# A change to a kernel

A Trainium2 kernel in raw Bass. Each change is traced through the code before it is run; then its result is given, and at the end why.

## The inputs

From the reference program:

~~~python
D_MODEL = 1024
BATCH = 1
SEQ = 1024
DEPTH = 1
DEC_BATCH = 8
DEC_SEQ = 8
PAST_LEN = 1024
PAGE_SIZE = 128
HG_HEADS = 4
HG_DK = 128
HG_DV = 128
HG_KW = HG_HEADS * HG_DK
HG_WIDTH = HG_HEADS * HG_DV
HG_CHUNK = 32
FOX_HEADS = 8
FOX_DH = 64
FOX_WIDTH = FOX_HEADS * FOX_DH
Q_BLOCK = 128
D_FF = 4 * D_MODEL
N_BRANCH = 2
N_MOD = 6
RMS_EPS = 1e-6
SPLIT_SIZES = (HG_KW, HG_KW, HG_WIDTH, HG_WIDTH, FOX_WIDTH, FOX_WIDTH, FOX_WIDTH, FOX_HEADS, N_BRANCH * D_MODEL)
IN_COLS = sum(SPLIT_SIZES)
SPLIT_IDX = [int(i) for i in np.cumsum(SPLIT_SIZES)[:-1]]
kernel_name = "hybrid_hgrn2_fox_adaln_step"
_drawn_inputs = setup_inputs
def setup_inputs(seed: int = 0) -> dict:
    key = jax.random.key(seed)
    ks = jax.random.split(key, 32)
    f32 = jnp.float32
    def nrm(k, shape, scale):
        return jax.random.normal(k, shape, f32) * scale
    n_pages = PAST_LEN // PAGE_SIZE
    n_used = DEC_BATCH * n_pages
    n_phys = n_used + max(1, n_used // 4)
    page_table = jax.random.permutation(ks[0], n_phys)[:n_used].reshape(DEC_BATCH, n_pages).astype(jnp.int32)
    return {
        'x_prompt': nrm(ks[1], (BATCH, SEQ, D_MODEL), 1.0),
        'x_sample': nrm(ks[2], (DEC_BATCH, DEC_SEQ, D_MODEL), 1.0),
        'c_prompt': nrm(ks[3], (BATCH, D_MODEL), 1.0),
        'c_sample': nrm(ks[4], (DEC_BATCH, D_MODEL), 1.0),
        'cache_k': nrm(ks[5], (DEPTH, n_phys, PAGE_SIZE, FOX_HEADS, FOX_DH), 1.0),
        'cache_v': nrm(ks[6], (DEPTH, n_phys, PAGE_SIZE, FOX_HEADS, FOX_DH), 1.0),
        'cache_logf': jax.nn.log_sigmoid(2.0 + nrm(ks[7], (DEPTH, n_phys, PAGE_SIZE, FOX_HEADS), 1.0)),
        'state_hgrn': nrm(ks[8], (DEPTH, DEC_BATCH, HG_HEADS, HG_DK, HG_DV), 0.5),
        'page_table': page_table,
        'ada_w': nrm(ks[9], (DEPTH, D_MODEL, N_MOD * D_MODEL), 0.5 * D_MODEL ** -0.5),
        'ada_b': nrm(ks[10], (DEPTH, N_MOD * D_MODEL), 0.02),
        'norm_mix_pre': 1.0 + nrm(ks[11], (DEPTH, D_MODEL), 0.02),
        'norm_mix_post': 1.0 + nrm(ks[12], (DEPTH, D_MODEL), 0.02),
        'norm_mlp_pre': 1.0 + nrm(ks[13], (DEPTH, D_MODEL), 0.02),
        'norm_mlp_post': 1.0 + nrm(ks[14], (DEPTH, D_MODEL), 0.02),
        'w_in': nrm(ks[15], (DEPTH, D_MODEL, IN_COLS), D_MODEL ** -0.5),
        'hgrn_lower_bounds': nrm(ks[16], (DEPTH + 1, HG_KW), 0.1),
        'hgrn_onorm': 1.0 + nrm(ks[17], (DEPTH, HG_DV), 0.02),
        'fox_b_f': 2.0 + nrm(ks[18], (DEPTH, FOX_HEADS), 0.1),
        'w_br_h': nrm(ks[19], (DEPTH, HG_WIDTH, D_MODEL), HG_WIDTH ** -0.5),
        'w_br_f': nrm(ks[20], (DEPTH, FOX_WIDTH, D_MODEL), FOX_WIDTH ** -0.5),
        'w_out': nrm(ks[21], (DEPTH, D_MODEL, D_MODEL), D_MODEL ** -0.5),
        'w_mlp_up': nrm(ks[22], (DEPTH, D_MODEL, D_FF), D_MODEL ** -0.5),
        'w_mlp_down': nrm(ks[23], (DEPTH, D_FF, D_MODEL), D_FF ** -0.5),
    }
def setup_inputs(seed=0):
    import zlib
    import numpy as np
    out = dict(_drawn_inputs(seed))
    spreads = {}
    factors = {'norm_mix_pre': 2.936,
     'norm_mix_post': 62.491,
     'norm_mlp_pre': 80.337,
     'norm_mlp_post': 113.319,
     'hgrn_onorm': 23.368,
     'cache_v': 2.953,
     'cache_logf': 64.0,
     'cache_k': 3.017}
    for name, (base, spread) in spreads.items():
        noise = np.random.default_rng([zlib.crc32(name.encode()), seed]).standard_normal(out[name].shape)
        drawn = base * np.exp(spread * noise) if base else spread * noise
        out[name] = __import__('jax').numpy.asarray(drawn.astype(out[name].dtype))
    for name, factor in factors.items():
        out[name] = (out[name] * factor).astype(out[name].dtype)
    return out
~~~

## The kernel

This version passes the check below. Parts that the changes do not touch are left out, as marked.

~~~python
from contextlib import ExitStack
import concourse.bass as bass
from concourse import mybir
F32 = mybir.dt.float32
F32R = mybir.dt.float32r
BF16 = mybir.dt.bfloat16
I32 = mybir.dt.int32
ALU = mybir.AluOpType
ACT = mybir.ActivationFunctionType
AX = mybir.AxisListType.X
P = 128
NEG = -1e30
EPS = 1e-6
HG_CHUNK = 32
def build_layer(nc, x_prompt, x_sample, c_prompt, c_sample, cache_k, cache_v, cache_logf, state_hgrn, page_table,
# ... lines 16 to 20 left out
    NB, LS, _ = x_sample.shape
    TS = NB * LS
    T = L + TS
    KD = D // P
    NT = L // P
# ... lines 26 to 38 left out
    HS = TS // 4
    NHB = FF // (8 * P)
# ... lines 41 to 72 left out
    with ExitStack() as ctx:
# ... lines 74 to 86 left out
        with nc.sbuf_tensor("x_cols", [P, KD, T], F32) as x_cols:
# ... lines 88 to 90 left out
        with nc.sbuf_tensor("key_room", [P, 8, 512], F32) as key_room:
# ... lines 92 to 116 left out
        stat = sb("stat", [P, NT + 1])
# ... lines 118 to 124 left out
        with nc.sbuf_tensor("mix", [P, G + HH, T], F32) as mix:
# ... lines 126 to 128 left out
        with nc.sbuf_tensor("work_r", [P, WORK], F32R) as work_r:
            pass
        work = sb("work", [P, WORK])
        def cut_r(at, n, rows=P):
# ... lines 133 to 145 left out
        psum = ctx.enter_context(nc.psum_tensor("psum", [P, 8 * 512], F32))
        def bank(i, a=0, b=512, rows=P):
# ... lines 148 to 160 left out
        x_landed = [sem(f"x_landed{i}") for i in range(NT // 2)]
# ... lines 162 to 193 left out
        y_ready, y_sq, y_rstd, x1_ready, x1_sq, x1_rstd, rows_calc, rows_tr, rows_stored, rows_landed = map(
            sem, ("y_ready", "y_sq", "y_rstd", "x1_ready", "x1_sq", "x1_rstd", "rows_calc", "rows_tr", "rows_stored",
                  "rows_landed"))
        x_stored = [sem(f"x_stored{i}") for i in range(3)]
        h2_scaled, h2_raw, h2_hi, pool_zeroed, hg_prep = map(
            sem, ("h2_scaled", "h2_raw", "h2_hi", "pool_zeroed", "hg_prep"))
        fin_scaled, fin_stored, fin_sample, fin_eps, merged_split = map(
            sem, ("fin_scaled", "fin_stored", "fin_sample", "fin_eps", "merged_split"))
        mw_landed = [sem(f"mw_landed{i}") for i in range(2)]
        mw_summed, mw_hi, mw_lo, prod_done, act_cp, fin_first, dve_read, y_added = map(
            sem, ("mw_summed", "mw_hi", "mw_lo", "prod_done", "act_cp", "fin_first", "dve_read", "y_added"))
# ... lines 205 to 210 left out
        def phase_end(eng, me, k, wait=True):
# ... lines 212 to 363 left out
        def tokens_of(v, s):
# ... lines 365 to 369 left out
            return v.rearrange(spread, c=H)[..., H - HS:H]
# ... lines 371 to 375 left out
        def merged_home(d):
            return merged_new[0].rearrange("p (j c) -> p j c", c=2 * P) if d == KD - 2 else \
                token_spread(x_cols[:, d, :])[:, :, 0:2 * P]
# ... lines 379 to 402 left out
        NQ = 16 * NHB
        NF = 5
# ... lines 405 to 417 left out
        assert len(JOBS) == NQ
        def up_count(g, b, p):
            return 16 * g + 4 * b + p
        STEPS = [4 if kind == "U" else 7 for kind, g, b, p in JOBS]
        FIRST = [sum(STEPS[0:q]) for q in range(NQ + 1)]
        PRODUCTS = [(q, i) for q in range(NQ) for i in range(STEPS[q])]
        DOWN_NO = [sum(kind == "D" for kind, g, b, p in JOBS[0:q]) for q in range(NQ + 1)]
        EVICTED = [(q, i) for q in range(NQ) for i in range(4 if JOBS[q][0] == "U" else 7)]
        FIRST_BANK = FIRST
        def block_end(e):
            return FIRST[JOBS.index(("D", e // 16, e // 4 % 4, 3)) + 1]
        def finished_in(q):
            if q and JOBS[q - 1][0] == "U" and q - 1 != LAST_UP and JOBS[q][0] == "U":
                return JOBS[q - 1]
            if q > 4 and JOBS[q - 1][0] == "D" and JOBS[q][0] == "U":
                return JOBS[q - 5]
            return None
        LAST_UP = max(q for q in range(NQ) if JOBS[q][0] == "U")
        def act_evictions(q):
            return 4 * (q - DOWN_NO[q]) + DOWN_NO[q]
        def job_bank(m):
            return bank((4, 5, 2, 3, 0, 1)[m % 6], 0, H)
        def weight_of(n):
            q, i = PRODUCTS[n]
            raw = mw_raw[q % 2]
            if JOBS[q][0] == "U":
                return raw[:, i // 2, 4 * (i % 2):4 * (i % 2) + 4, :]
            return (raw[:, 0, 0:4, :], w_sum[0], w_sum[1], raw[:, 0, 4:8, :], w_sum[2], w_sum[3], raw[:, 1, 4:8, :])[i]
        A_DONE = JOBS.index(("D", 0, NHB - 1, 3)) + 1
        FIN_AT = [FIRST[A_DONE] + 2 * f for f in range(NF)]
        LAST_BANKS = [(4, 5, 2, 3, 0, 1)[(FIRST[NQ] - 1 - back) % 6] for back in range(6)]
        LATE = sorted((0, 2, 4), key=lambda at: -min(LAST_BANKS.index(at), LAST_BANKS.index(at + 1)))
        FIN_BANK = [[6, 6, 6, 6, 6], [6, LATE[0], LATE[1], LATE[2], 6]]
        fin_tok = [[words(at, 1024, rows=P if f < 4 else 2 * HS)
                    for f, at in enumerate((U_AT[2], 23680, 23680 + 4 * H, 26632, 51688))],
                   [words(U_AT[0] + 1024 * f, 1024, rows=P if f < 4 else 2 * HS) for f in range(NF)]]
# ... lines 454 to 459 stand in the diff
        def fin_rows(f):
            return P if f < 4 else 2 * HS
        def fin_psum(g, f):
            at = 512 * FIN_BANK[g][f]
            return psum[0:fin_rows(f), at:at + 1024]
        def pt_column(e, kb):
            low = (e // 2 + 1) // 2
            return 2048 + P * kb if kb < low else 2560 + P * (kb - low)
        def score_span(a, gg):
            n = P * (a // 2 + 1)
            if a < 2 and gg == 1:
                return 1536 + 512 * a, n
            return 1024 * (a % 2) + (0 if n <= 512 else 512 - n // 2), n
        def by_batch(ap):
            return ap.rearrange("p (b l) -> p b l", l=LS)
        def per_batch(v, d):
            return v[:, d, 1:NC].unsqueeze(2).broadcast_to([P, NB, LS])
        block = ctx.enter_context(nc.Block())
        @block.sync
        def _(sp):
            sp.dma_start(c_rows[0:KD, :], c_prompt[0].rearrange("(k p) -> k p", p=P)).then_inc(c_landed, 16)
            sp.dma_start(c_rows[KD:NC * KD, :], c_sample.rearrange("b (k p) -> (b k) p", p=P)).then_inc(c_landed, 16)
            for t in range(0, NT, 2):
                sp.dma_start(xall[:, t, :], xp_v[:, t, :]).then_inc(x_landed[t // 2], 16)
# ... lines 484 to 544 left out
            def load_x(s):
                src = xs_v if ORDER[s] == NT else xp_v[:, ORDER[s], :]
                sp.dma_start(x_tok[s % 3][0:token_rows(s), :], src).then_inc(x_landed[s % 3], 16)
# ... lines 548 to 558 left out
            for d in range(KD - 2):
                if d >= 3:
                    sp.wait_ge(x_landed[d % 3], 32 + 16)
                sp.dma_start(merged_home(d), merged_dram[d].rearrange("p (j c) -> p j c", c=2 * P))\
                    .then_inc(x_landed[d % 3], 16)
# ... lines 564 to 571 left out
            for v in range(3):
                load_rows(v, rows_p[v], rows_s[v], rows_landed)
                load_out(5 + v)
            def load_weights(q):
                kind, g, b, p = JOBS[q]
                if q >= 2:
                    sp.wait_ge(mw_lo, FIRST[q - 1])
# ... lines 579 to 586 left out
            def load_post2(g):
                sp.dma_start(post2_p[g].rearrange("p (d x) -> p d x", x=P),
                             rows_of[0, 3].unsqueeze(0).broadcast_to([P, KD, P])).then_inc(rows_landed, 16)
                for i in range(NB // 2):
                    sp.dma_start(post2_s[g][LS * i:LS * i + LS, :].rearrange("p (d x) -> p d x", x=P),
                                 rows_of[1 + 4 * g + i, 3].unsqueeze(0).broadcast_to([LS, KD, P]))\
                        .then_inc(rows_landed, 16)
            sp.wait_ge(w_lo_ready, U_OUT + KD)
            load_weights(0)
            for s in range(NT + 1):
                r = token_rows(s)
                if s == NT:
                    sp.wait_ge(y_ready, NT + 1)
                    load_weights(1)
                sp.wait_ge(x1_ready, s + 1)
                sp.dma_start(yp_v[:, ORDER[s], :] if r == P else ys_v, x_tok[s % 3][0:r, :]).then_inc(x_stored[s % 3], 16)
                if s + 3 < NT + 1:
                    sp.wait_ge(x_stored[s % 3], 16 * (s // 3 + 1))
                    sp.wait_ge(h2_scaled, s + 1)
                    load_x(s + 3)
            for q in range(2, NQ):
                load_weights(q)
                if q == A_DONE + 1:
                    sp.wait_ge(rows_stored, 64 + 32)
                    sp.wait_ge(prod_done, FIRST[A_DONE])
                    load_post2(0)
            sp.wait_ge(mw_lo, FIRST[NQ - 1])
            load_post2(1)
            def rows_out(g, f):
                return yp_v[:, 4 * g + fin_tile_at(g, f), :] if f < 4 else ys_v[2 * HS * g:2 * HS * (g + 1), :]
            for i in range(3):
# ... lines 618 to 627 stand in the diff
            pool.drain()
            pool.affine_select(out=ident[:, :], in_=ident[:, :], compare_op=ALU.not_equal, fill=1.0, base=0,
                               pattern=[[-1, P]], channel_multiplier=1)
            pool.drain().then_inc(consts, 1)
            pool.memset(causal_neg[:, :], 0.0)
            pool.memset(ones[:, :], 1.0)
            pool.memset(tile_mask[:, :], 1.0)
            pool.memset(chunk_mask_s[:, :], 1.0)
            pool.memset(batch_mask[:, :], 1.0)
            pool.memset(new_neg_room[:, :], NEG)
            pool.memset(not_after[:, :, :], 1.0)
            pool.memset(pick_cols[:, :], 0.0)
            pool.memset(neg_pick_s[:, :], 0.0)
            pool.memset(half[:, :], -0.5)
            pool.drain()
            pool.affine_select(out=causal_neg[:, :], in_=causal_neg[:, :], compare_op=ALU.is_ge, fill=NEG, base=0,
                               pattern=[[-1, P]], channel_multiplier=1)
            def keep(ap, base, pattern, mul, fill):
                pool.affine_select(out=ap, in_=ap, compare_op=ALU.is_ge, fill=fill, base=base, pattern=pattern,
                                   channel_multiplier=mul)
            def chunks_only(ap, n, c):
                v = ap.rearrange("p (a b) -> p a b", b=c)
                keep(ap, 0, [[1, n]], -1, 0.0)
                pool.drain()
# ... lines 652 to 672 left out
            for first, last, step in ((0, 4, 2), (4, NT + 1, 5)):
                pool.wait_ge(x_norm, step)
                nc.gpsimd.tensor_tensor(stat[:, first:last], stat[:, first:last], half[:, first:last], ALU.pow)\
# ... lines 676 to 741 left out
            with pool.Fori(0, HH) as h:
# ... lines 743 to 748 left out
                for c in (1, 0):
                    nc.gpsimd.tensor_tensor(to_end[:, :, c:c + 1], to_end[:, :, c + 1:c + 2], decay_of(c + 1), ALU.mult)
                    pool.drain()
                nc.gpsimd.tensor_tensor(tile_decay.unsqueeze(2), to_end[:, :, 0:1], decay_of(0), ALU.mult)
# ... lines 753 to 788 left out
            def rstd(cell, done):
                nc.gpsimd.tensor_scalar(cell, cell, EPS, None, ALU.add)
                pool.drain()
                nc.gpsimd.tensor_tensor(cell, cell, half[0:cell.shape[0], 0:1], ALU.pow).then_inc(done, 1)
            def y_scale(s):
                pool.wait_ge(y_sq, s + 1)
                rstd(stat[0:token_rows(s), s:s + 1], y_rstd)
# ... lines 796 to 802 left out
                                     (rows_p if r == P else rows_s)[2][0:r, :])
                pool.drain().then_inc(h2_raw, 1)
            pool.wait_ge(rows_landed, 16 * 3 * (NB + 1))
            for s in range(4):
                y_scale(s)
            for s in range(3):
                x1_scale(s)
            for s in range(3):
                add_shift(s)
            y_scale(4)
            for s in range(3, NT + 1):
                x1_scale(s)
                if s < NT:
                    add_shift(s)
                if s != 4 and s + (2 if s == 3 else 1) <= NT:
                    y_scale(s + (2 if s == 3 else 1))
            def sample_columns(g):
                pool.wait_ge(y_added, 4 * NHB * (g + 1) + g)
                for (upper, half), cell in CELL.items():
                    pool.tensor_copy(y_samples[:, 4 * upper:4 * upper + 4, half, :], yT[:, :, cell, H - HS:H])
                pool.drain().then_inc(fin_sample, 1)
            def fin_scale(g, f):
                pool.wait_ge(y_sq, NT + 1 + NF * g + f + 1)
                cell = stat[0:fin_rows(f), f:f + 1]
                nc.gpsimd.tensor_scalar(cell, cell, EPS, None, ALU.add).then_inc(fin_eps, 1)
# ... lines 828 to 834 stand in the diff
            for i in range(3):
                pool.wait_ge(x_stored[i], 16 * (NT + 1) // 3)
            sample_columns(0)
            for f in range(NF):
                fin_scale(0, f)
                fin_store(0, f)
            sample_columns(1)
            fin_scale(1, 0)
            fin_scale(1, 1)
# ... lines 844 to 850 stand in the diff
            def hi(base, per, it, j):
                n, slot, landed = number(base, per, it, j)
                split_hi(act, n, slot, landed)
            for t in range(1, NT, 2):
                act.dma_start(xall[:, t, :], xp_v[:, t, :]).then_inc(x_landed[t // 2], 16)
            act.dma_start(xs_tile, xs_v).then_inc(xs_landed, 16)
            def rows(at, n, src):
                act.dma_start(vec_rows[at:at + n, :], src).then_inc(vecs_landed, 16)
            rows(V_AB, NM, ada_b[0].rearrange("(k p) -> k p", p=P))
            rows(V_N1, KD, norm_mix_pre[0].rearrange("(k p) -> k p", p=P))
            rows(V_P1, KD, norm_mix_post[0].rearrange("(k p) -> k p", p=P))
            rows(V_N2, KD, norm_mlp_pre[0].rearrange("(k p) -> k p", p=P))
            rows(V_P2, KD, norm_mlp_post[0].rearrange("(k p) -> k p", p=P))
            rows(V_ON, 1, hgrn_onorm)
            rows(V_L0, 2 * HH, hgrn_lower_bounds[0:2].rearrange("r (h p) -> (r h) p", p=P))
            act.dma_start(fox_b[:, :], fox_b_f.rearrange("a h -> h a")).then_inc(vecs_landed, 16)
            act.sem_inc(w_hi_ready, 1)
            act.wait_ge(dve_consts_ready, 1)
            act.wait_ge(vecs_tr, 1)
            ACTIVATE(c_act[:, :], bank(7, 0, NC * KD), ACT.Silu)
            ACTIVATE(c_pad[:, :, 0:NC], bank(7, 0, NC * KD).rearrange("p (c k) -> p k c", k=KD), ACT.Silu)
            act.drain().then_inc(c_ready, 1)
            for t in (0, 1, 2, 4, 6):
                if t % 2 == 0:
                    act.wait_ge(x_landed[t // 2], 32)
                ACTIVATE(junk, xall[:, t, :], ACT.Square, accum_out=stat[:, t:t + 1])
# ... lines 877 to 881 left out
            ACTIVATE(junk[0:TS, :], xs_tile, ACT.Square, accum_out=stat[0:TS, NT:NT + 1])
            act.wait_ge(x_norm, 3)
            act.drain().then_inc(x_norm, 1)
            for t in range(NT):
# ... lines 886 to 889 left out
                ACTIVATE(x_cols[:, :, P * t:P * t + P], psum[:, 1024 + 1024 * (t % 2):2048 + 1024 * (t % 2)]
# ... lines 891 to 896 left out
            for d in range(KD):
                ACTIVATE(h_hi[:, d, 0:L], x_cols[:, d, 0:L], ACT.Identity, scale=pre1[:, d, 0:1],
# ... lines 899 to 905 left out
            ACTIVATE(omlb[:, :], lb_diff[:, :], ACT.Sigmoid, scale=-1.0)
# ... lines 907 to 911 left out
            def log_forget():
                ACTIVATE(lf_a, lf_T, ACT.Abs, bias=fox_b[:, 0:1])
                act.drain()
                ACTIVATE(lf_a, lf_a, ACT.Exp, scale=-1.0)
# ... lines 916 to 923 left out
            def heads(it, first=False, last=False):
                for gg in range(2):
                    g = 2 * it + gg
                    for j, (dst, scale) in enumerate(((fkT, 1.0), (fqT, float(DH) ** -0.5), (fvT, 1.0))):
# ... lines 928 to 936 left out
                        ACTIVATE(dst, acc(slot), ACT.Copy, scale=scale)
                        for head in range(2):
# ... lines 939 to 942 left out
                            if j == 1:
                                for rows in (own, other):
                                    ACTIVATE(q_hi[head][rows, 0:L], acc(slot)[own, 0:L], ACT.Copy, scale=scale)
# ... lines 946 to 953 left out
                    for a in range(17):
                        if a and a % 2 == 0:
                            high_copy(a - 1)
                        if a < 16:
# ... lines 958 to 961 left out
                            ACTIVATE(probs[a % 2][:, 0:n], psum[:, at:at + n], ACT.Exp,
                                     bias=nmax[:, a % 2:a % 2 + 1], accum_out=sums[:, a:a + 1])
# ... lines 964 to 982 left out
            def sample(b, last=False):
                act.wait_ge(smax_ready, b + 1)
                ACTIVATE(sP, psum[:, 0:PAST + TS], ACT.Exp, bias=nmax[:, 0:1], accum_out=sums[:, 0:1])
# ... lines 986 to 997 left out
            with act.Fori(0, HH) as h:
                act.wait_ge(unit_done, 4 * h + (U_HG + 1))
                a0 = acc(U_HG % 2)
                ACTIVATE(hK, a0, ACT.Sigmoid, scale=-1.0)
# ... lines 1002 to 1005 left out
                ACTIVATE(hQ, acc((U_HG + 1) % 2), ACT.Copy, scale=float(DK) ** -0.5).then_inc(acc_read, 1)
# ... lines 1007 to 1011 left out
                ACTIVATE(hN, hB, ACT.Exp, scale=-1.0)
# ... lines 1013 to 1018 left out
                for t in range(NT + 1):
# ... lines 1020 to 1025 left out
                    ACTIVATE(hF[0:r, P * (t % 2):P * (t % 2) + P], h_otok[0:r, t, :],
                             ACT.Square, accum_out=h_ms[0:r, t:t + 1])
# ... lines 1028 to 1030 left out
            def merged_high(e):
# ... lines 1032 to 1034 left out
                if d < KD - 2:
                    act.wait_ge(x_landed[d % 3], 32 + 16 * (d // 3 + 1))
# ... lines 1037 to 1100 left out
            def token_squares(s, src, ready, cell, done):
                act.wait_ge(ready, s + 1)
                ACTIVATE(sq_out[0:token_rows(s), :], src, ACT.Square, scale=1.0 / 32.0, accum_out=cell)
                act.drain().then_inc(done, 1)
            def y_squares(s):
                r = token_rows(s)
                token_squares(s, psum[0:r, y_out(s):y_out(s) + 1024], y_ready, stat[0:r, s:s + 1], y_sq)
            def x1_squares(s):
                r = token_rows(s)
                token_squares(s, x_tok[s % 3][0:r, :], x1_ready, stat2[0:r, s:s + 1], x1_sq)
            def high_part(s):
                act.wait_ge(h_tr, NT + s + 1)
                src = h2_cols(s)
                if ORDER[s] == NT:
                    src = src.rearrange("p k (j c) -> p k j c", c=HS)
                ACTIVATE(tokens_of(h_hi, s), src, ACT.Copy).then_inc(h2_hi, 1)
            def weight_high(n):
# ... lines 1118 to 1122 left out
                if n >= RING:
                    act.wait_ge(prod_done, n - RING + 1)
# ... lines 1125 to 1154 left out
            def up_high(job, top):
                _, g, b, p = job
                e = up_count(g, b, p)
                if e >= 4:
                    act.wait_ge(prod_done, block_end(e - 4))
                if e >= 16 and b == 0 and p == 2:
                    act.wait_ge(fin_first, 16)
                if e >= 16 and b == 0 and p == 3:
                    act.wait_ge(fin_scaled, NF)
                if e == 1:
                    for i in range(3):
                        act.wait_ge(x_stored[i], 16 * (NT + 1) // 3)
# ... lines 1167 to 1169 left out
                    ACTIVATE(ut_h[p], u_new[:, 4:8, :], ACT.Copy).then_inc(u_high, 1)
                else:
                    act.wait_ge(u_squared, 2 * e + 2)
                    ACTIVATE(ub_h[p], u_new[:, 1:4, :], ACT.Copy).then_inc(u_high, 1)
            def copy_out(q):
                d = DOWN_NO[q]
                act.wait_ge(prod_done, FIRST[q] + 1)
                if d >= 2:
                    act.wait_ge(y_added, d - 1)
                if d == 16:
                    act.wait_ge(fin_stored, 16 * (NF - 1))
                ACTIVATE(job_copy[d % 2][:, C11, :], job_bank(FIRST_BANK[q]), ACT.Copy).then_inc(act_cp, 1)
            def relu_out(q, tile):
                _, g, b, p = JOBS[q]
                act.wait_ge(prod_done, FIRST[q] + 2 * tile + 2)
                act.wait_ge(u_split, 2 * up_count(g, b, p))
                for half in range(2):
                    ACTIVATE(u_new[:, CELL[tile, half], :], job_bank(FIRST_BANK[q] + 2 * tile + half), ACT.Relu)\
                        .then_inc(act_cp, 1)
            def square(job, tile):
                _, g, b, p = job
                act.wait_ge(u_squared, 2 * up_count(g, b, p) + tile)
                act.drain()
                cells = u_new[:, 2 * tile:2 * tile + 2, :]
                ACTIVATE(cells, cells, ACT.Square).then_inc(u_squared, 1)
# ... lines 1195 to 1201 stand in the diff
                if not up and i == 0:
                    copy_out(q)
                if i == 0 and finished_in(q):
                    up_high(finished_in(q), False)
                    up_high(finished_in(q), True)
                if n - 1 in FIN_AT:
                    fin_squares(0, FIN_AT.index(n - 1))
                if up and i % 2 == 1:
                    relu_out(q, i // 2)
                    if JOBS[q + 1][0] == "U" or q == LAST_UP:
                        square(JOBS[q], i // 2)
                if not up and p == 0 and q - 1 != LAST_UP and i in (1, 2):
                    square(JOBS[q - 1], i - 1)
                if n + RING < len(PRODUCTS):
                    weight_high(n + RING)
                if q == LAST_UP and i == 3:
                    up_high(JOBS[q], False)
                    up_high(JOBS[q], True)
                if n == 1:
                    high_part(8)
                if n == 9:
                    act.wait_ge(rows_tr, 2)
                    ACTIVATE(post2_T, bank(7, 0, P, rows=KD * NC), ACT.Copy)
                    act.drain()
                    act.dma_start(rows_dram[:, 3, :], post2_T).then_inc(rows_stored, 16)
            for f in range(NF):
                fin_squares(1, f)
        @block.vector
        def _(dve):
# ... lines 1231 to 1234 left out
            v.memset(stat[:, :], 1.0)
# ... lines 1236 to 1239 left out
            def square_of(t):
                dve.wait_ge(x_landed[t // 2], 32)
                v.tensor_tensor(squares, xall[:, t, :], xall[:, t, :], ALU.mult)
                dve.drain()
                v.tensor_reduce(stat[:, t:t + 1], squares, axis=AX, op=ALU.add)
                dve.drain()
            def mean(first, last):
                v.tensor_scalar(stat[:, first:last], stat[:, first:last], 1.0 / D, EPS, ALU.mult, ALU.add)\
# ... lines 1248 to 1253 left out
            for t in range(NT):
# ... lines 1255 to 1259 left out
                v.tensor_scalar(xall[:, t, :], xall[:, t, :], stat[:, t:t + 1], None, ALU.mult).then_inc(x_scaled, 1)
            v.tensor_scalar(xs_tile, xs_tile, stat[0:TS, NT:NT + 1], None, ALU.mult).then_inc(x_scaled, 1)
            dve.wait_ge(vecs_copied, 1)
            v.tensor_sub(lb_diff[:, :], vec[:, V_L0:V_L0 + HH], vec[:, V_L1:V_L1 + HH])
            v.tensor_scalar(new_neg_own, bank(6, P, P + LS).unsqueeze(1).broadcast_to([P, NB, LS]), -NEG, NEG,
                            ALU.mult, ALU.add)
            dve.wait_ge(mod_step, 2)
            v.tensor_tensor(mod[:, 0:NM1, :].rearrange("p (c m) i -> p c m i", m=4),
                            bank(2).rearrange("p (m c x) -> p c m x", c=4, x=32)[:, :, :, 0:NC],
                            vec[:, V_AB:V_AB + NM1].rearrange("p (c m) -> p c m", m=4).unsqueeze(3)
                            .broadcast_to([P, 4, 4, NC]), ALU.add)
            dve.drain()
            def times_norm(dst, row, weight, plus_one):
                w = vec[:, weight:weight + KD].unsqueeze(2).broadcast_to([P, KD, NC])
                v.scalar_tensor_tensor(dst[:, :, :], mod[:, row * KD:row * KD + KD, :], 1.0 if plus_one else 0.0, w,
                                       ALU.add, ALU.mult)
# ... lines 1276 to 1279 left out
            v.tensor_tensor(hs_tmp, bank(1).rearrange("p (d b l) -> p d b l", b=NB, l=LS),
                            pre1[:, :, 1:NC].unsqueeze(3).broadcast_to([P, KD, NB, LS]), ALU.mult)
            dve.drain()
            v.tensor_tensor(hs_tmp, hs_tmp, mod[:, 0:KD, 1:NC].unsqueeze(3).broadcast_to([P, KD, NB, LS]), ALU.add)
            dve.drain().then_inc(hs_step, 1)
            flat = junk[:, 0:KD * TS].rearrange("p (d t) -> p d t", t=TS)
            def h_tile(d):
                if d >= 3:
                    dve.wait_ge(ff_used, d - 2)
                v.tensor_scalar(h_f32[d % 3][:, 0:L], x_cols[:, d, 0:L], pre1[:, d, 0:1], mod[:, d, 0:1], ALU.mult,
                                ALU.add)
# ... lines 1291 to 1303 left out
            def log_forget():
                dve.wait_ge(lf_ln, 1)
                dve.wait_ge(pool_zeroed, 1)
                v.tensor_scalar(lf_m, lf_T, fox_b[:, 0:1], 0.0, ALU.add, ALU.min)
# ... lines 1308 to 1310 left out
                v.tensor_tensor_scan(lf_d, scan_ones[0:FH, :], lf_T[:, 0:L], 0.0, ALU.mult, ALU.add)
# ... lines 1312 to 1388 left out
            v.tensor_tensor_scan(d_past[:, 0:PAST], scan_ones, psum[0:TS, 1536:1536 + PAST], 0.0, ALU.mult,
                                 ALU.add)
            dve.drain()
            dve.wait_ge(lf_new_moved, 16 * NB)
            v.tensor_tensor_scan(d_past[:, PAST:PAST + LS], scan_ones[:, 0:LS], d_past[:, PAST:PAST + LS],
                                 d_past[:, PAST - 1:PAST], ALU.mult, ALU.add)
# ... lines 1395 to 1399 left out
            def queries(b):
                for i in range(2):
                    v.tensor_copy(sQ[64 * i:64 * i + 64, :, LS * i:LS * i + LS],
                                  q_new[64 * i:64 * i + 64, :, bass.ds(b * LS, LS)])
                    v.tensor_scalar(pick[64 * i:64 * i + 64, :], neg_pick_s[:, :], batch_mask[:, bass.ds(b, 1)], None,
                                    ALU.mult)
# ... lines 1406 to 1424 left out
            def sample(b, first=False, last=False, before_last=False):
# ... lines 1426 to 1441 left out
                v.tensor_scalar(sO, bank(7, 0, P), rinv[:, 0:1], None, ALU.mult).then_inc(so_copied, 1)
# ... lines 1443 to 1457 left out
            def head(h, last=False):
                dve.wait_ge(acc_read, 4 * h + (U_HG + 1))
                om, lbh = omlb[:, bass.ds(h, 1)], lb[:, bass.ds(h, 1)]
                v.tensor_tensor(hK, hK, om.broadcast_to([P, T]), ALU.mult)
                v.tensor_tensor(hF, hF, om.broadcast_to([P, T]), ALU.mult)
                dve.drain()
                v.tensor_tensor(hF, hF, lbh.broadcast_to([P, T]), ALU.add).then_inc(fb_ready, 1)
                lo(U_HG, 4, h, 2)
                dve.wait_ge(eb_ready, 2 * h + 1)
                v.tensor_tensor_scan(hB, reset[:, :], hF, 0.0, ALU.mult, ALU.add).then_inc(fb_ready, 1)
# ... lines 1468 to 1473 left out
                v.tensor_tensor(hK[:, 0:L].rearrange("p (n c) -> p n c", c=HG_CHUNK),
                                hN[:, 0:L].rearrange("p (n c) -> p n c", c=HG_CHUNK),
                                chunk_ends(hE[:, 0:L], HG_CHUNK), ALU.mult)
                v.tensor_tensor(by_batch(hK[:, L:T]), by_batch(hN[:, L:T]), chunk_ends(hE[:, L:T], LS), ALU.mult)
# ... lines 1478 to 1481 left out
                v.tensor_tensor(kE.rearrange("p (t c x) -> p t c x", c=CP, x=HG_CHUNK),
                                hK[:, 0:L].rearrange("p (t c x) -> p t c x", c=CP, x=HG_CHUNK),
                                to_end.unsqueeze(3).broadcast_to([P, NT, CP, HG_CHUNK]), ALU.mult)
                dve.drain().then_inc(hg_ops, 1)
                v.tensor_tensor(q_from1[:, :, HG_CHUNK:2 * HG_CHUNK], in_tiles(hQ[:, 0:L], 3, 4),
                                decay_of(2).broadcast_to([P, NT, HG_CHUNK]), ALU.mult)
                dve.drain()
                dve.wait_ge(hg_prep, 2 * h + 2)
                v.tensor_tensor(q_from0[:, :, HG_CHUNK:3 * HG_CHUNK], q_from1,
                                decay_of(1).broadcast_to([P, NT, 2 * HG_CHUNK]), ALU.mult)
                dve.drain()
                v.tensor_tensor(in_tiles(qS, 1, 4), q_from0, decay_of(0).broadcast_to([P, NT, 3 * HG_CHUNK]), ALU.mult)
# ... lines 1494 to 1505 left out
                v.tensor_tensor(kd_by_b, h_kdtok[0:TS, NT, :].unsqueeze(1).broadcast_to([TS, NB, DK]),
                                batch_mask[:, :].unsqueeze(2).broadcast_to([TS, NB, DK]), ALU.mult)
                dve.drain().then_inc(masked_ready, 1)
                for t in range(NT):
# ... lines 1510 to 1518 left out
                    v.scalar_tensor_tensor(states[(t + 1) % 4], states[t % 4], tile_decay[:, t:t + 1],
                                           bank(6 + t % 2, 0, P), ALU.mult, ALU.add).then_inc(s_ready, 1)
# ... lines 1521 to 1527 left out
                for b in range(NB):
                    end = L + LS * (b + 1) - 1
                    v.scalar_tensor_tensor(s_states[:, b, :], s_states[:, b, :], hE[:, end:end + 1],
                                           psum[:, P * b:P * b + P], ALU.mult, ALU.add)
                dve.drain().then_inc(s_new_ready, 1)
                dve.wait_ge(hss_ready, h + 1)
                v.tensor_scalar(h_ms, h_ms, 1.0 / DV, EPS, ALU.mult, ALU.add).then_inc(hms_ready, 1)
                dve.wait_ge(hrstd, h + 1)
                v.tensor_tensor(h_otok[:, 0:NT, :], h_otok[:, 0:NT, :],
                                h_ms[:, 0:NT].unsqueeze(2).broadcast_to([P, NT, DV]), ALU.mult)
                v.tensor_scalar(h_otok[0:TS, NT, :], h_otok[0:TS, NT, :], h_ms[0:TS, NT:NT + 1], None, ALU.mult)
# ... lines 1539 to 1541 left out
                for i, (a, b, src) in enumerate(((L, T, bank(2, 0, TS)), (0, L, psum[:, 3072:3072 + L]))):
                    dve.wait_ge(ho_tr, 2 * h + i + 1)
                    v.scalar_tensor_tensor(mixed_head[:, a:b], src, vec[:, V_ON:V_ON + 1], hS[:, a:b], ALU.mult,
                                           ALU.mult).then_inc(ho_mixed, 1)
# ... lines 1546 to 1561 left out
            def merge_pair(it, first=False, last=False):
                for dd in range(2):
# ... lines 1564 to 1599 left out
                    v.tensor_tensor(mod[:, bass.ds(at, 4), :], bank(7, 0, P).rearrange("p (m x) -> p m x", x=32)[:, :, 0:NC],
                                    vec[:, bass.ds(at, 4)].unsqueeze(2).broadcast_to([P, 4, NC]), ALU.add)\
# ... lines 1602 to 1625 left out
            def y_normed(s):
                r = token_rows(s)
                dve.wait_ge(y_rstd, s + 1)
                if s >= 3:
                    dve.wait_ge(h_tr, NT + s - 2)
                v.scalar_tensor_tensor(y_tok[s % 3][0:r, :], psum[0:r, y_out(s):y_out(s) + 1024], stat[0:r, s:s + 1],
                                       rows_for(s)[0][0:r, :], ALU.mult, ALU.mult).then_inc(acc_read, 1)
                dve.drain()
            def add_x(s):
                r = token_rows(s)
                dve.wait_ge(x_landed[s % 3], 16 * (s // 3 + 5))
                v.tensor_add(x_tok[s % 3][0:r, :], x_tok[s % 3][0:r, :], y_tok[s % 3][0:r, :])
                dve.drain().then_inc(x1_ready, 1)
            def x1_normed(s):
                r = token_rows(s)
                dve.wait_ge(x1_rstd, s + 1)
                v.scalar_tensor_tensor(y_tok[s % 3][0:r, :], x_tok[s % 3][0:r, :], stat2[0:r, s:s + 1],
                                       rows_for(s)[1][0:r, :], ALU.mult, ALU.mult)
                dve.drain().then_inc(h2_scaled, 1)
            def low_part(s):
                dve.wait_ge(h2_hi, s + 1)
                src = h2_cols(s)
                if ORDER[s] == NT:
                    src = src.rearrange("p k (j c) -> p k j c", c=HS)
                v.tensor_sub(tokens_of(h_lo, s), src, tokens_of(h_hi, s).bitcast(F32)).then_inc(h_split, 1)
            def weight_sum(q, j):
                raw = mw_raw[q % 2]
                dve.wait_ge(mw_landed[q % 2], 32 * (q // 2 + 1))
                if DOWN_NO[q]:
                    before = max(r for r in range(q) if JOBS[r][0] == "D")
                    dve.wait_ge(mw_lo, FIRST[before] + (1, 2, 4, 5)[j] + 1)
                if DOWN_NO[q] == 16 and j == 0:
                    dve.wait_ge(fin_stored, 16 * (NF - 1))
                if j in (1, 3):
                    dve.wait_ge(mw_summed, 4 * DOWN_NO[q] + j // 2 + 1)
                a, b, op = ((raw[:, 1, 0:4, :], raw[:, 1, 4:8, :], ALU.add), (w_sum[0], raw[:, 0, 0:4, :], ALU.subtract),
# ... lines 1662 to 1667 left out
            dve.wait_ge(rows_landed, 16 * 3 * (NB + 1))
# ... lines 1669 to 1719 left out
            def output(q, i):
                kind, g, b, p = JOBS[q]
                d = DOWN_NO[q]
                n, cells, u2 = FIRST[q], job_copy[d % 2], job_u2[d % 2]
                out = yT[:, p, :, :] if b == 0 else cells
                dve.wait_ge(prod_done, n + i + 1)
                if i == 2:
                    dve.wait_ge(act_cp, act_evictions(q) + 1)
                    if b == 0 and p == 0:
                        if g:
                            dve.wait_ge(y_ready, NT + 1 + NF)
# ... lines 1731 to 1737 left out
                if i == 4:
                    v.tensor_add(cells[:, C21, :], u2, job_bank(n + 4)).then_inc(dve_read, 1)
                    if q == NQ - 1:
# ... lines 1741 to 1744 left out
                    if q == NQ - 1:
                        dve.wait_ge(dve_read, 8 * d + 5)
                        v.tensor_add(yT[:, p, C22, :], yT[:, p, C22, :], cells[:, C22, :])
                if i == 5:
                    dve.wait_ge(dve_read, 8 * d + 3)
                    v.tensor_add(out[:, C12, :], cells[:, C12, :], job_bank(n + 5)).then_inc(dve_read, 1)
                    if q == NQ - 1:
                        dve.wait_ge(dve_read, 8 * d + 6)
                        v.tensor_add(yT[:, p, C12, :], yT[:, p, C12, :], cells[:, C12, :]).then_inc(y_added, 1)
                if i == 6:
                    v.tensor_add(out[:, C21, :], cells[:, C21, :], job_bank(n + 6)).then_inc(dve_read, 1)
                    if q == NQ - 1:
# ... lines 1757 to 1764 left out
            def fin_tile(g, f):
                dve.wait_ge(rows_landed, 16 * (3 * (NB + 1) + (1 + NB // 2) * (g + 1)))
                dve.wait_ge(y_rstd, NT + 1 + NF * g + f + 1)
                r = fin_rows(f)
                v.scalar_tensor_tensor(fin_tok[g][f], fin_psum(g, f), stat[0:r, f:f + 1],
                                       (post2_p if f < 4 else post2_s)[g], ALU.mult, ALU.mult).then_inc(fin_scaled, 1)
            for n, (q, i) in enumerate(PRODUCTS):
                up, p = JOBS[q][0] == "U", JOBS[q][3]
                if i == 0 and finished_in(q):
                    if JOBS[q - 1][0] == "U":
                        for part in range(4):
                            combine(JOBS[q - 1], part)
                    up_low(finished_in(q), False)
                    up_low(finished_in(q), True)
                if not up and i >= 2:
                    output(q, i)
                if not up and p == 3 and q - 4 != LAST_UP and i in (1, 2, 3, 4):
                    combine(JOBS[q - 4], i - 1)
                at = (0, 1, 2, 3) if up else (0, 1, 3, 4)
                if i in at and q + 1 < NQ and JOBS[q + 1][0] == "D":
                    weight_sum(q + 1, at.index(i))
                if q == LAST_UP and i == 3:
                    for part in range(4):
                        combine(JOBS[q], part)
                if n - 1 in FIN_AT:
                    fin_tile(0, FIN_AT.index(n - 1))
                if n + RING < len(PRODUCTS):
                    weight_low(n + RING)
                if q == LAST_UP and i == 3:
                    up_low(JOBS[q], False)
                    up_low(JOBS[q], True)
                if n == 0:
                    x1_normed(8)
                    v.tensor_add(y_tok[2], y_tok[2], rows_p[2])
# ... lines 1799 to 1811 stand in the diff
            c_cols = c_act[:, :].rearrange("p (c k) -> p k c", k=KD)
            pe.wait_ge(consts, 1)
            pe.wait_ge(c_landed, 32)
            tr(bank(7, 0, NC * KD), c_rows[:, :], ident[0:NC * KD, 0:NC * KD]).then_inc(vecs_tr, 1)
            pe.wait_ge(c_ready, 1)
            def mod_tile(k):
                pe.wait_ge(ada_landed[k % 6], 16 * (k // 6) + 16)
                for c in range(4):
                    last = mm(bank(0)[32 * c:32 * c + 32, :], c_pad[:, k, :], ada_ring[k % 6][:, 512 * c:512 * c + 512],
                              start=(k == 0), stop=(k == KD - 1))
                last.then_inc(ada_used, 1)
            def x_tile(t):
                pe.wait_ge(x_scaled, t + 1)
                if t >= 2:
                    pe.wait_ge(h_copied, t - 1)
                for d in range(KD):
                    last = tr(psum[:, 1024 + 1024 * (t % 2) + P * d:1024 + 1024 * (t % 2) + P * d + P],
                              xall[:, t, P * d:P * d + P], ident[:, :])
                last.then_inc(h_tr, 1)
            x_tile(0)
            x_tile(1)
            mod_tile(0)
            x_tile(2)
            x_tile(3)
            mod_tile(1)
# ... lines 1837 to 2217 left out
            for k in range(KD):
# ... lines 2219 to 2221 left out
                for s in range(4):
# ... lines 2223 to 2227 left out
                    if k == KD - 1:
                        last.then_inc(y_ready, 1)
# ... lines 2230 to 2235 left out
            for s in range(4, NT + 1):
                pe.wait_ge(acc_read, U_OUT + (s - 3 if s < 6 else s - 1))
                for k in range(KD):
                    last = out_step(s, k)
                    if k == KD - 1:
                        last.then_inc(y_ready, 1)
# ... lines 2242 to 2257 left out
            def up_product(n):
# ... lines 2259 to 2273 left out
                last.then_inc(prod_done, 1)
# ... lines 2275 to 2279 left out
                    for w, m in ((ring_hi, high), (ring_hi, low), (ring_lo, high)):
                        done = mm(job_bank(FIRST_BANK[q] + i), w[n % RING][:, k, :], m[k][:, at, :],
                                  start=(k == 0 and w is ring_hi and m is high), stop=(k == 3 and w is ring_lo))
                return done
            def down_product(n):
                q, i = PRODUCTS[n]
                _, g, b, p = JOBS[q]
                early = RING if q == LAST_UP + 1 else 0
                for j in range(early if i == 0 else 0):
                    pe.wait_ge(mw_lo, n + j + 1)
                    bank_free(FIRST_BANK[q] + j)
                    down_steps(n + j, 0, 3)
                if i >= early:
                    pe.wait_ge(mw_lo, n + 1)
                    bank_free(FIRST_BANK[q] + i)
                if p == 0 and i < 2:
                    pe.wait_ge(u_split, 2 * up_count(g, b, 4) - 1 + i)
                down_steps(n, 3 if i < early else 0, 4).then_inc(prod_done, 1)
            def fin_transposed(g, f):
                at, t = 512 * FIN_BANK[g][f], fin_tile_at(g, f)
                if f == 0:
                    pe.wait_ge(y_added, 4 * NHB * (g + 1))
                if g == 1 and f == 2:
                    pe.wait_ge(y_added, 4 * NHB * 2 + 1)
                if g == 0 and f > 0:
# ... lines 2305 to 2310 stand in the diff
                    src = y_samples[:, c, :, :].rearrange("p h c -> p (h c)") if f == 4 else \
                        yT[:, c % 4, CELL[c // 4, t // 2], P * (t % 2):P * (t % 2) + P]
                    last = tr(psum[0:fin_rows(f), at + P * c:at + P * c + P], src, ident[:, :])
                last.then_inc(y_ready, 1)
            pe.wait_ge(h_split, KD + 7)
            for n, (q, i) in enumerate(PRODUCTS):
                if n in (2, 4):
                    pe.wait_ge(acc_read, U_OUT + 7 + n // 2)
                if JOBS[q][0] == "U":
                    if JOBS[q][1:] == (1, 0, 0):
                        pe.wait_ge(h_split, KD + NT + 1)
                    up_product(n)
                else:
                    down_product(n)
                if n == 0:
                    h2_transposed(7)
                if n == 4:
                    h2_transposed(8)
                if n == 8:
                    pe.wait_ge(h_split, KD + NT + 1)
                    pe.wait_ge(rows_calc, 2)
                    tr(bank(7, 0, P, rows=KD * NC), post2[:, :, :].rearrange("p d i -> p (d i)"), ident[:, :])\
                        .then_inc(rows_tr, 1)
                if n in FIN_AT:
                    fin_transposed(0, FIN_AT.index(n))
            for f in range(NF):
# ... lines 2337 to 2360 left out
~~~

## The check

Each version is built for the chip and then run in the instruction-level simulator with its race detector on. The run must end, and the outputs must be finite and agree with the reference within bounds. A version can fail by a data race, a semaphore race, a deadlock, NaN or inf, wrong values, a read of memory that it has not written, or a refusal by the build. The simulator fills memory that was never written with NaN and refuses most reads of bytes that still belong to an earlier tile.

## Change 1, to the kernel above

~~~diff
--- before.py
+++ after.py
@@ -454,6 +454,8 @@
         post2_p = [words(U_AT[3], 1024), words(17408, 1024)]
         post2_s = [words(U_AT[3] + 1024, 1024, rows=2 * HS), words(18432, 1024, rows=2 * HS)]
         x1_last = words(27752, 1024)
+        x1_samples = x_cols[0:2 * HS, 0, 0:1024]
+        last_squares = x_cols[:, 1, 0:1024]
         y_samples = words(52712, KD, 2, HS)
         def fin_tile_at(g, f):
             return f if g == 0 else (2, 3, 0, 1, 4)[f]
@@ -618,10 +620,14 @@
                 sp.wait_ge(x_stored[i], 16 * (NT + 1) // 3)
             sp.wait_ge(mw_lo, FIRST[NQ])
             sp.dma_start(x1_last, rows_out(1, 3)).then_inc(x_landed[3], 16)
-            sp.wait_ge(x1_ready, NT + 2)
-            sp.dma_start(rows_out(1, 3), fin_tok[1][3]).then_inc(x_stored[0], 16)
-            sp.wait_ge(x_stored[0], 16 * (NT + 1) // 3 + 16)
-            sp.wait_ge(fin_stored, 16 * (2 * NF - 2))
+            sp.wait_ge(prod_done, FIRST[NQ - 1])
+            sp.dma_start(x1_samples, rows_out(1, 4)).then_inc(x_landed[2], 16)
+            for i in range(2):
+                sp.wait_ge(x1_ready, NT + 2 + i)
+                sp.dma_start(rows_out(1, 3 + i), fin_tok[1][3 + i]).then_inc(x_stored[i], 16)
+            for i in range(2):
+                sp.wait_ge(x_stored[i], 16 * (NT + 1) // 3 + 16)
+            sp.wait_ge(fin_stored, 16 * (2 * NF - 3))
         @block.gpsimd
         def _(pool):
             pool.memset(ident[:, :], 0.0)
@@ -828,7 +834,7 @@
                 pool.wait_ge(fin_eps, NF * g + f + 1)
                 nc.gpsimd.tensor_tensor(cell, cell, half[0:fin_rows(f), 0:1], ALU.pow).then_inc(y_rstd, 1)
             def fin_store(g, f):
-                pool.wait_ge(fin_scaled, NF * g + f + 1)
+                pool.wait_ge(fin_scaled, NF * g + f + 1 + g)
                 dst = yp_v[:, 4 * g + fin_tile_at(g, f), :] if f < 4 else ys_v[2 * HS * g:2 * HS * (g + 1), :]
                 pool.dma_start(dst, fin_tok[g][f], accum_op=ALU.add)\
                     .then_inc(fin_first if g == 0 and f == 0 else fin_stored, 16)
@@ -844,7 +850,6 @@
             for f in range(2, NF):
                 fin_scale(1, f)
                 fin_store(1, f - 2)
-            fin_store(1, NF - 1)
         @block.scalar
         def _(act):
             copy, ACTIVATE = nc.scalar.copy, nc.scalar.activation
@@ -1195,7 +1200,7 @@
             def fin_squares(g, f):
                 act.wait_ge(y_ready, NT + 1 + NF * g + f + 1)
                 r = fin_rows(f)
-                ACTIVATE(fin_tok[g][f], fin_psum(g, f), ACT.Square, scale=1.0 / 32.0, accum_out=stat[0:r, f:f + 1])
+                ACTIVATE(last_squares[0:r, :] if g else fin_tok[g][f], fin_psum(g, f), ACT.Square, scale=1.0 / 32.0, accum_out=stat[0:r, f:f + 1])
                 act.drain().then_inc(y_sq, 1)
             for n, (q, i) in enumerate(PRODUCTS):
                 up, p = JOBS[q][0] == "U", JOBS[q][3]
@@ -1799,13 +1804,32 @@
                     dve.drain().then_inc(h2_raw, 1)
                 if n == 1:
                     low_part(8)
-            for f in range(NF):
-                fin_tile(1, f)
-                if f == 3:
-                    dve.wait_ge(fin_scaled, NF + f + 1)
-                    dve.wait_ge(x_landed[3], 32 + 16)
-                    v.tensor_add(fin_tok[1][f], fin_tok[1][f], x1_last)
-                    dve.drain().then_inc(x1_ready, 1)
+            def last_weighted(f):
+                dve.wait_ge(y_ready, NT + 1 + NF + f + 1)
+                return v.tensor_mul(fin_tok[1][f], fin_psum(1, f), (post2_p if f < 4 else post2_s)[1])
+            def last_scaled(f):
+                dve.wait_ge(y_rstd, NT + 1 + NF + f + 1)
+                v.tensor_scalar(fin_tok[1][f], fin_tok[1][f], stat[:, f:f + 1], None, ALU.mult).then_inc(fin_scaled, 1)
+            def last_added(f, rows):
+                dve.wait_ge(y_rstd, NT + 1 + NF + f + 1)
+                v.scalar_tensor_tensor(fin_tok[1][f], fin_tok[1][f], stat[0:fin_rows(f), f:f + 1], rows, ALU.mult,
+                                       ALU.add).then_inc(x1_ready, 1)
+            dve.wait_ge(rows_landed, 16 * (3 * (NB + 1) + (1 + NB // 2) * 2))
+            last_weighted(0)
+            dve.drain().then_inc(fin_scaled, 1)
+            last_weighted(1)
+            dve.drain()
+            last_scaled(0)
+            last_weighted(3)
+            dve.drain()
+            last_scaled(1)
+            fin_tile(1, 2)
+            dve.wait_ge(x_landed[3], 32 + 16)
+            last_added(3, x1_last)
+            last_weighted(4)
+            dve.drain()
+            dve.wait_ge(x_landed[2], 16 * 8)
+            last_added(4, x1_samples)
         @block.tensor
         def _(pe):
             mm, tr = nc.tensor.matmul, nc.tensor.transpose
@@ -2305,6 +2329,7 @@
                     pe.wait_ge(fin_scaled, f)
                 if g == 1 and f == 4:
                     pe.wait_ge(fin_scaled, NF + 1)
+                    pe.wait_ge(y_sq, NT + 1 + NF + 1)
                 if f == 4:
                     pe.wait_ge(fin_sample, g + 1)
                 for c in range(KD):
~~~

### Trace

1. The hunks, in diff order.
   - Names: `x1_samples` (32 rows) over `x_cols[.,0,.]`, and `last_squares` over `x_cols[.,1,.]`.
   - Sync tail: a new load of `rows_out(1, 4)` on `x_landed[2]`, plain stores for f = 3 and 4 on `x_stored[0]` and `x_stored[1]`, and the final `fin_stored` count is lowered.
   - `fin_store`: the wait is raised by g.
   - Pool tail: `fin_store(1, NF - 1)` is removed.
   - `fin_squares`: for g = 1 the elementwise output goes to `last_squares`.
   - Vector tail: products of PSUM and post2 run before the rstd, which is applied later. It touches `fin_tok[1]`, `stat`, `fin_scaled`, `x1_ready`.
   - Tensor: `fin_transposed(1, 4)` also waits on `y_sq`.

2. Constants: TS = 64, NT = 8, NB = 8, HS = 16, NF = 5, T = 1088. `x_cols` is [128, 8, 1088], so columns 0:1024 of planes 0 and 1 are in bounds. `fin_rows(4)` = 32 matches both `x1_samples` and `fin_tok[1][4]`. All operands start at partition 0, so no quadrant mismatch arises.

3. Does `x_landed[2]` reach exactly 128? The first x loads give 32 (`t = 4` on sync, `t = 5` on scalar). `merged_home` for d = 2 and 5 adds 32, giving 64. `load_x` for s = 2, 5, 8 adds 48, giving 112, which agrees with `16 * (s // 3 + 5)` at s = 8. The new load gives 128, and the wait is `16 * 8`. Before it is issued, 112 was already waited for in `add_x(8)`, and sync has passed `x1_ready`, so only one transfer is in flight. `x_landed[3]` goes from 32 to 48 and its wait is 48.

4. `x1_ready`: nine from `add_x`, then 10 from `last_added(3)` and 11 from `last_added(4)`. Sync waits for `NT + 2 + i` = 10 and 11. The increments sit on the producing instructions, so each signals completion. `x_stored[0]` and `x_stored[1]` stand at 48 and become 64, which is what sync waits for; all 48 had been waited for first.

5. `fin_scaled`: 5 after g = 0. The drain after `last_weighted(0)` makes 6, `last_scaled(0)` 7, `last_scaled(1)` 8, `fin_tile(1, 2)` 9. `fin_store(1, f)` waits for 5 + f + 2 = 7, 8, 9. Each number is met only after that tile's final value. Tiles 3 and 4 are not accumulated by the pool.

6. `fin_stored`: four stores from g = 0 (the first goes to `fin_first`) and three from g = 1 make 7 · 16 = 112. The wait is `16 * (2 * NF - 3)` = 112.

7. DRAM: `rows_out(1, 4)` is `ys_v[32:64]`. It was written by the earlier x1 store, and sync waits for all three `x_stored` before reading. `fin_store(0, 4)` accumulates into rows 0 to 31 only. The new store to rows 32 to 63 follows `last_added(4)`, which waited for the load. Tile f = 3 reads and stores tile 5, untouched by any g = 1 accumulate (tiles 6, 7, 4). No overlap.

8. Values: tiles 0 and 1 become (psum · post2) · rstd, the old product in another order. Tiles 3 and 4 become that plus x1, so a plain store is right.

9. Vector read-after-write: a drain stands between `last_weighted(0)` and `last_scaled(0)`, between `last_weighted(1)` and `last_scaled(1)`, between `last_weighted(3)` and `last_added(3)`, and between `last_weighted(4)` and `last_added(4)`. `rows_landed` is waited for before the first post2 read.

10. Who else touches `fin_tok[1][f]`? Before, ACT wrote it after `y_ready`; now only DVE does, after the same `y_ready`. PE increments it after its last products, so PE's reads of the U area are over. The earlier `fin_tok[0][0]` store was covered by ACT's `fin_first` wait, which leads to `u_high` and then DVE. The WAR closes.

11. Could bank 6 be overwritten early? `fin_transposed(1, 4)` writes banks 6 and 7, where tile 0 sat. It waits for `fin_scaled` 6 (DVE has read) and `y_sq` 9 + 5 + 1 = 15 (ACT has squared tile 0). Both readers are covered; without the second wait ACT would be unordered.

12. Deadlock? DVE at `last_weighted(3)` needs `y_ready` 18; PE reaches it without waiting on DVE's later steps. Tile 4 on PE needs 6 and 15, both early. Pool runs `fin_scale(1, 2)` before `fin_store(1, 0)`, so `fin_tile(1, 2)` gets its rstd. `fin_scale(1, 3)` precedes `fin_store(1, 1)`, and `fin_scale(1, 4)` precedes `fin_store(1, 2)`; each itself waits on another engine only for `y_sq`. No cycle in the printed lines.

13. `last_squares` is written five times by ACT, with `act.drain()` between the writes, and nothing reads it. Do ACT or the `x1_samples` DMA hit live data in `x_cols`? ACT starts after `y_ready`, hence after all products and y additions. The DMA starts after `mw_lo` `FIRST[NQ]` and `prod_done` `FIRST[NQ - 1]`, so it may overlap the last job. What shares `x_cols` during the MLP lies in left-out lines. ACT's `fin_stored` wait in `copy_out` at d = 16 covers the g = 0 tiles. No printed line shows a live reader.

14. PSUM: ACT's square and DVE's `last_weighted` of one tile both wait only on `y_ready`, so both may read the same bank at once. Formerly `y_rstd` put DVE after ACT. The Trainium skill's PSUM page says such read-with-read pairs raise a collision on the chip, with wrong data. That is a real hazard on hardware. As data accesses, two reads have no conflicting order and return the same bytes; whether the simulator's detector counts a read pair as a bank conflict is not shown. This stays open.

15. Weighing: every count balances, all write orders close, and values agree. The riskiest new access is DVE's early PSUM read. Its write side is closed by `pe.wait_ge(fin_scaled, NF + 1)`, while its read-read overlap with ACT is a chip hazard that a detector of conflicting accesses would let through. The unseen occupants of `x_cols` are the second risk. The forecast is a pass in the simulator, with a bank conflict as the main alternative.

Verdict before the run: it passes the check (chance of passing: 70 in 100).

### Result

The version failed with a data race.

~~~text
PsumBankConflict: PSUM bank conflict (core 0): Activation READ(psum) and the earlier DVE READ(psum) both use PSUM bank 6, partitions 0-31, and nothing orders them: the earlier instruction is DVE instruction #1714 and engine Activation is only synchronized with DVE instructions through #1711.
Prior Instruction I-10699 : DVE TensorTensor wait:S[y_ready]>=15 out=[dt.float32@region3_set:[[16576, 128], [1, 1024]]] in=[dt.float32@psum_set+3072:[[4096, 128], [1, 1024]], dt.float32@region0_set:[[6144, 128], [1, 1024]]] op=AluOpType.mult 
Current Instruction I-6793 : ACT Activation wait:S[y_ready]>=15 out=[dt.float32@x_cols_set+1088:[[8704, 128], [1, 1024]], dt.float32@stat_set:[[9, 128], [1, 1]]] in=[dt.float32@psum_set+3072:[[4096, 128], [1, 1024]], 0, 0.03125, 0] func=ActivationFunctionType.Square 
~~~

## Trying a fix

Step 14 found it: DVE TensorTensor #1714 is `last_weighted(0)`, the Activation is `fin_squares(1, 0)`, and both wait only for `y_ready` 15 on bank 6. DVE needs the matching `y_sq` count; placed in `last_weighted`, it covers tiles 0, 1, 3 and 4 and stays ahead of `y_rstd`.

~~~diff
--- before.py
+++ after.py
@@ -1806,5 +1806,5 @@
                     low_part(8)
             def last_weighted(f):
-                dve.wait_ge(y_ready, NT + 1 + NF + f + 1)
+                dve.wait_ge(y_sq, NT + 1 + NF + f + 1)
                 return v.tensor_mul(fin_tok[1][f], fin_psum(1, f), (post2_p if f < 4 else post2_s)[1])
             def last_scaled(f):
~~~

`y_sq` rises on ACT's drain after the square, and that square followed `y_ready`, so one wait orders DVE after both ACT's read and PE's write. PE needs only `fin_scaled` 6 and `y_sq` 15 for tile 4, so no cycle forms. `fin_tile(1, 2)` is already ordered through `y_rstd`. The left-out occupants of `x_cols`, under `last_squares` and `x1_samples`, remain the main risk. Chance of passing: 84 in 100.

The patched version passed the check.

The run confirms that the `y_sq` wait clears the conflict in the simulator, with `last_squares` and `x1_samples` kept; the patched version was not run on a chip. The patch cures the fault. It gives up the overlap of a tile's square and product. For tiles 0, 1, 3 and 4, ACT could wait for DVE's product instead, which was not run; tile 2's product needs the rstd and must follow the square. The forecast's "PE needs only" is false: tile 4 also waits for `fin_sample` at `g + 1` = 2.

## Why change 1 failed

Two engines may not access one PSUM bank and quadrant at once, reads included; the Trainium skill's PSUM page reports `PSUM_COLLISION` for ScalarE-read with VectorE-read, with mostly wrong data for the colliding readers. Before the change, `fin_tile` waited for `y_rstd`, which Pool raises only after `pool.wait_ge(y_sq, NT + 1 + NF * g + f + 1)`. This kernel on a chip: not run.

The trace in hindsight. Step 14 reached the exact pair and the lost ordering. It then treated two reads as having "no conflicting order", and step 15 assumed that the detector "would let through" the overlap. Nothing supported that: the PSUM page counts reads against reads as collisions. With one shared wait and no other link, the unordered pair followed from the printed code.

Step 13 also overstates: tile 0's `y_ready` follows `y_added` at 4 · NHB · 2 = 32, while `fin_transposed(1, 2)` waits for 33. Additions to `yT` may thus still be running when ACT squares tile 0. This did not cause the result.

The second doubt, other users of `x_cols`, did not show as a fault: the patched version keeps both `x1_samples` and `last_squares` and passes the check.

The counts in steps 3 to 6 and 11 hold on recount. In the patched version the second PE wait of step 11 is implied: `fin_scaled` 6 now follows `y_sq` 15.

To carry over. When a change moves one engine's PSUM access ahead of a wait that ordered it with another engine's access to the same bank and quadrant, look for another order between the two, in either direction, directly or through a third engine; two reads of one bank and quadrant conflict too.
